# A change to a kernel

A Trainium2 kernel in raw Bass. Each change is traced through the code before it is run; then its result is given, and at the end why.

## The inputs

From the reference program:

~~~python
D_MODEL = 1024
BATCH = 1
SEQ = 512
DEPTH = 2
N_HEADS = 16
N_KV_HEADS = 2
HEAD_DIM = 64
GROUP = N_HEADS // N_KV_HEADS
ROT_DIM = HEAD_DIM // 4
ROPE_THETA = 500000.0
WINDOW = 128
BLOCK = 128
CONV_CH = D_MODEL // 2
CONV_WIDTH = 31
D_FF = -(-(8 * D_MODEL) // (3 * 256)) * 256
EPS = 1e-6
Q_W = N_HEADS * HEAD_DIM
KV_W = N_KV_HEADS * HEAD_DIM
IN_W = Q_W + 2 * KV_W + 2 * CONV_CH + 2 * D_MODEL
SPLITS = tuple(int(s) for s in np.cumsum([Q_W, KV_W, KV_W, CONV_CH, CONV_CH, D_MODEL])[:])
DEPTH_2 = 1
EXPAND = 2
D_MIX = EXPAND * D_MODEL
D_SSD = D_MIX // 2
D_SB = D_MIX - D_SSD
N_SSD_HEADS = D_SSD // HEAD_DIM
N_SB_HEADS = D_SB // HEAD_DIM
SSD_GROUPS = 2
SSD_STATE = 128
CONV_WIDTH_2 = 4
D_CONV = D_SSD + 2 * SSD_GROUPS * SSD_STATE
SSD_CHUNK = 128
SB_BLOCK = 128
D_FF_2 = -(-8 * D_MODEL // (3 * 256)) * 256
N_MOD = 6
IN_SPLITS = [int(s) for s in np.cumsum([D_SSD, D_CONV, N_SSD_HEADS, D_SB, D_SB])]
D_IN_PROJ = IN_SPLITS[-1] + D_SB
def setup_inputs(seed=0):
    out = dict(first_inputs(seed))
    for name, value in second_inputs(seed + 1).items():
        if name != "x":
            out[name + "_2"] = value
    return out
def setup_inputs(seed=0):
    import zlib
    import numpy as np
    out = dict(_drawn_inputs(seed))
    spreads = {}
    factors = {'norm_mix': 4.391,
     'q_norm': 8.0,
     'k_norm': 8.0,
     'sinks': 8.0,
     'conv_b': 2.93,
     'conv_ln_g': 5.027,
     'conv_ln_b': 5.571,
     'norm_ffn': 2.827,
     'b_ada_2': 5.878,
     'norm1_w_2': 8.0,
     'conv_b_2': 64.0,
     'd_skip_2': 200.0,
     'ssd_norm_w_2': 173.07,
     'q_norm_w_2': 80.627,
     'k_norm_w_2': 86.918,
     'norm2_w_2': 22.727}
    for name, (base, spread) in spreads.items():
        noise = np.random.default_rng([zlib.crc32(name.encode()), seed]).standard_normal(out[name].shape)
        drawn = base * np.exp(spread * noise) if base else spread * noise
        out[name] = __import__('jax').numpy.asarray(drawn.astype(out[name].dtype))
    for name, factor in factors.items():
        out[name] = (out[name] * factor).astype(out[name].dtype)
    return out
~~~

## The kernel

This version passes the check below. Parts that the changes do not touch are left out, as marked.

~~~python
import concourse.bass as bass
from concourse import mybir
from contextlib import ExitStack
F32, F32R, BF16 = mybir.dt.float32, mybir.dt.float32r, mybir.dt.bfloat16
ACT, ALU = mybir.ActivationFunctionType, mybir.AluOpType
AX = mybir.AxisListType
P, T, D = 128, 512, 1024
KT = D // P
BLK = T // P
DEPTH = 2
HD, NH = 64, 16
FT = 22
CT, TAPS = 4, 31
# ... lines 14 to 20 stand in the diff
N_CHUNKS = C_BLOCK2 + 127
def columns(spec):
    at, out = 0, {}
# ... lines 24 to 27 left out
LAYER_PARAMS, LAYER_COLS = columns([("norm_mix", KT), ("norm_ffn", KT), ("qk_gain", 9), ("sink", NH),
                                    ("conv_w", CT * TAPS), ("conv_b", CT), ("ln_g", CT), ("ln_b", CT)])
XT = 12
MIX_PARAMS, MIX_COLS = columns([("c", KT), ("b_ada", 48), ("norm1", KT), ("norm2", KT), ("conv_w", XT * 4),
# ... lines 32 to 34 left out
CONSTS, N_CONSTS = columns([("ident", P), ("ones", P), ("halves", 64), ("later", P), ("keep", P), ("swap", P),
                            ("cos", T), ("sin", T)])
def build(nc, x_t, stream, ada, params, consts, masks, spreads, out_t):
    ctx = ExitStack()
    with ctx:
        def sb(name, shape, dt=F32, on=ctx):
            return on.enter_context(nc.sbuf_tensor(name, shape, dt))
        def stage(name):
            return ctx.enter_context(nc.semaphore(name))
# ... lines 44 to 47 left out
        hh, hl = sb("hh", [P, KT, T], F32R), sb("hl", [P, KT, T], F32R)
        raw = sb("raw", [P, RR, D])
        wh, wl = sb("wh", [P, RW, D], F32R), sb("wl", [P, RW, D], F32R)
        tmp = sb("tmp", [P, 6, T])
        par, cst = sb("par", [P, N_PARAMS]), sb("cst", [P, N_CONSTS])
# ... lines 53 to 59 stand in the diff
        mod_gain = sb("mod_gain", [P, 2, KT])
        small = sb("small", [P, 3])
        eps, q_gain, neg_a = small[:, 0:1], small[:, 1:2], small[0:NH, 2:3]
        neg_sink = sb("neg_sink", [P, NH])
        row_max, neg_max, sink_arg = sb("row_max", [P, 2, 4]), sb("neg_max", [P, 2, 4]), sb("sink_arg", [P, 2, 4])
        rms = row_max[:, 0, :]
        touched = row_max[:, 1, 0:1]
        den, sink_exp, rden = sb("den", [P, 2, 4]), sb("sink_exp", [P, 2, 4]), sb("rden", [P, 2, 4])
        with ExitStack() as region:
            q = sb("q", [P, KT, T], F32, region)
            th = sb("th", [P, 2, KT, T], F32, region)
            prob = sb("prob", [P, 2, 4, 2 * P], F32, region)
            prob_t = sb("prob_t", [P, 2, 4, P], F32, region)
            k = sb("k", [P, T], F32, region)
# ... lines 74 to 80 stand in the diff
            ch, cl = sb("ch", [P, CT, T], F32R, region), sb("cl", [P, CT, T], F32R, region)
        with ExitStack() as region:
# ... lines 83 to 107 left out
        bank = ctx.enter_context(nc.psum_tensor("bank", [P, 8, T], F32))
        flat = bank[:, :, :].rearrange("p a t -> p (a t)")
        tmp_flat = tmp[:, :, :].rearrange("p a t -> p (a t)")
        SB_AT, SB_ALL = {0: 0, 1: 512, 3: 896, 2: 1024}, 1280
# ... lines 112 to 116 left out
        params_in, consts_in, tables_in, masks_in = (stage(n) for n in ("params_in", "consts_in", "tables_in", "masks_in"))
# ... lines 118 to 120 left out
        used = stage("used")
        eps_ready = stage("eps_ready")
        consts_ready = stage("consts_ready")
        sq_ready, sq_used = stage("sq_ready"), stage("sq_used")
        root_ready, rstd_ready = stage("root_ready"), stage("rstd_ready")
# ... lines 126 to 133 stand in the diff
        conv_ready, mean_ready, centred, conv_normed = (stage(n) for n in ("conv_ready", "mean_ready", "centred", "conv_normed"))
# ... lines 135 to 148 left out
        y_normed, ssdh_ready, ssdl_ready = (stage(n) for n in ("y_normed", "ssdh_ready", "ssdl_ready"))
# ... lines 150 to 156 stand in the diff
        rms_spread, scaled = stage("rms_spread"), stage("scaled")
        sum_ready = stage("sum_ready")
# ... lines 159 to 162 left out
        def par_l(l, name, j=0, n=1):
            at = l * LAYER_COLS + LAYER_PARAMS[name][0] + j
            return par[:, at:at + n]
        def par_m(name, j=0, n=1, rows=P):
            at = DEPTH * LAYER_COLS + MIX_PARAMS[name][0] + j
            return par[0:rows, at:at + n]
        def cst_of(name):
            at, n = CONSTS[name]
            return cst[:, at:at + n]
        ident, ones, swap, halves = cst_of("ident"), cst_of("ones"), cst_of("swap"), cst_of("halves")
# ... lines 173 to 186 stand in the diff
            return done - 1 if done > SSD_FIRST + SSD_STEP * h // KT else None
# ... lines 188 to 216 left out
        def _(pool):
# ... lines 218 to 229 left out
            def linked(instruction):
                links[0] += 1
# ... lines 232 to 238 stand in the diff
                else:
                    multiplied = linked(nc.gpsimd.tensor_scalar(product, glu[:, 0, j:j + T], w, None, ALU.mult))
                    pool.wait_ge(pool_linked, multiplied)
                    added = linked(nc.gpsimd.tensor_tensor(acc, acc, product, ALU.add))
                if j == TAPS - 1:
                    pool.wait_ge(pool_linked, added)
                    nc.gpsimd.tensor_scalar(acc, acc, 0.5, par_l(l, "conv_b"), ALU.mult, ALU.add).then_inc(pool_conv, 1)
            links = [0]
            done = 0
            for l in range(DEPTH):
# ... lines 249 to 257 stand in the diff
                done = c0 + C_GATE + 16 + RW
            rests(done, N_CHUNKS)
        @block.scalar
        def _(act):
            links = [0]
            def link(instruction):
                links[0] += 1
                instruction.then_inc(act_linked, 1)
                act.wait_ge(act_linked, links[0])
            af = nc.scalar.activation
            n_chunks = N_CHUNKS
            def round_chunk(c, wait_used=True):
                if isinstance(c, int) and c >= n_chunks:
                    return
                return round_slot(c, c % RW, c % RR, 16 * (c // RR + 1), wait_used)
# ... lines 273 to 277 left out
            def square(item, src):
                if item >= 2:
                    act.wait_ge(sq_used, item - 1)
                af(tmp[:, item % 2, :], src, ACT.Square).then_inc(sq_ready, 1)
            def root_of(item, dst, src, mean):
                act.wait_ge(sq_used, item)
                af(dst, src, ACT.Sqrt, bias=eps[0:src.shape[0], :], scale=mean).then_inc(root_ready, 1)
# ... lines 285 to 293 left out
            act.wait_ge(eps_ready, 1)
# ... lines 295 to 304 stand in the diff
                    else:
                        act.wait_ge(x_new, 16 * l - 8 + t + 1)
                    square(s0 + SQ_MIX + t, x[:, t, :])
                    af(hh[:, t, :], x[:, t, :], ACT.Copy, scale=par_l(l, "norm_mix", t)).then_inc(hh_ready, 1)
# ... lines 309 to 326 stand in the diff
                    b = 2 * (g % 2)
                    act.wait_ge(max_ready, 2 * (16 * l + g) + 1)
                    if g >= 2:
# ... lines 330 to 336 stand in the diff
                for g in range(16):
                    n, kv, j = group(g)
# ... lines 339 to 349 left out
                    if g == 13:
                        for t in range(CT):
                            act.wait_ge(centred, CT * l + (t + 1 if t < 3 else CT))
                            af(tmp[:, LN_TMP[t], :], conv[:, t, :], ACT.Square).then_inc(sq_ready, 1)
                    if g == 15:
                        for t in range(CT):
                            act.wait_ge(conv_normed, CT * l + t + 1)
# ... lines 357 to 365 stand in the diff
                                     bank[half, 7, :].rearrange("p (a b) -> p a b", a=4), ACT.Copy).then_inc(pv_out, 1)
# ... lines 367 to 536 left out
        def _(dve):
# ... lines 538 to 540 left out
            def link(instruction):
                links[0] += 1
                instruction.then_inc(dve_linked, 1)
                dve.wait_ge(dve_linked, links[0])
            def invert(dst, src):
                roots[0] += 1
                dve.wait_ge(root_ready, roots[0])
                nc.vector.reciprocal(dst, src).then_inc(rstd_ready, 1)
                dve.wait_ge(rstd_ready, roots[0])
# ... lines 550 to 560 left out
            for l in range(DEPTH):
# ... lines 562 to 572 left out
                if l == 0:
# ... lines 574 to 578 left out
                    nc.vector.tensor_copy(ident_bf[:, :], ident).then_inc(consts_ready, 1)
# ... lines 580 to 632 stand in the diff
# ... lines 633 to 635 left out
                    link(tt(den[:, s, :], den[:, s, :], sink_exp[:, s, :], ALU.add))
# ... lines 637 to 661 stand in the diff
                        dve.wait_ge(mean_ready, l + 1)
# ... lines 663 to 670 stand in the diff
                        dve.wait_ge(conv_ready, (CT - 1) * (l + 1))
                        for t in range(CT):
                            tt(conv[:, t, :], conv[:, t, :], tmp[:, 5, :], ALU.add).then_inc(centred, 1)
                    if g == 15:
                        for t in range(CT):
                            tt(conv[:, t, :], conv[:, t, :], tmp[:, 5, :], ALU.mult).then_inc(conv_normed, 1)
# ... lines 677 to 687 stand in the diff
                        tt(tmp[:, 4, :], conv[:, 0, :], conv[:, 1, :], ALU.add)
                        link(tt(tmp[:, 5, :], conv[:, 2, :], conv[:, 3, :], ALU.add))
                        tt(tmp[:, 5, :], tmp[:, 4, :], tmp[:, 5, :], ALU.add).then_inc(conv_summed, 1)
# ... lines 691 to 702 left out
                def merged_rest(m):
                    dve.wait_ge(mh_ready, KT * l + m + 1)
                    stt(ml[:, m, :], tmp[:, 4 + m % 2, :], 0.5, mh[:, m, :].bitcast(F32), ALU.mult, ALU.subtract).then_inc(ml_ready, 1)
                for m in range(KT):
                    s = m % 2
# ... lines 708 to 714 stand in the diff
                    dve.wait_ge(gated, KT * l + m + 1)
                    tt(tmp[:, 4 + s, :], tmp[:, 2 + s, :], q[:, m, :], ALU.add).then_inc(merged, 1)
# ... lines 717 to 724 left out
                gained_rest(2 * l + 1, KT - 1, par_l(l, "norm_ffn", KT - 1))
                invert(rstd[:, :], root[:, :])
# ... lines 727 to 733 stand in the diff
                        tt(tmp[:, 2 + p, :], bank[:, b, :], rstd[:, :], ALU.mult).then_inc(lin_free, 1)
                        dve.wait_ge(used, i * 4 + (cg + 2 * p + 2))
                        tt(tmp[:, 4 + p, :], bank[:, b + 1, :] if b < 3 else bank[:, 0, :], rstd[:, :], ALU.mult).then_inc(lin_free, 1)
# ... lines 737 to 962 left out
        def _(pe):
            mm = nc.tensor.matmul
            def three(dst, slot, blk, xh, xl, start, stop):
                w = slice(blk * P, blk * P + P)
                mm(dst, wh[:, slot, w], xh, start=start, stop=False)
                mm(dst, wh[:, slot, w], xl, start=False, stop=False)
                return mm(dst, wl[:, slot, w], xh, start=False, stop=stop)
            def tile(c, slot, b, xh, xl, before=lambda kk: None):
                pe.wait_ge(lo_ready, c + 1)
                for kk in range(KT):
                    before(kk)
                    last = three(bank[:, b, :], slot, kk, xh[:, kk, :], xl[:, kk, :], kk == 0, kk == KT - 1)
                last.then_inc(used, 1)
            def sum_squares(item, dst, weights, start, stop):
                pe.wait_ge(sq_ready, item + 1)
                mm(dst, weights, tmp[:, item % 2, :], start=start, stop=stop).then_inc(sq_used, 1)
# ... lines 979 to 984 stand in the diff
                last.then_inc(sum_ready, 1)
                pe.wait_ge(rstd_ready, RB + 1 if n == 0 else RB + 6)
# ... lines 987 to 996 left out
# ... lines 997 to 1062 stand in the diff
                        if i % 2 == 0:
                            mm(bank[:, b + i // 2, :], ident_bf[:, :], win_mask[:, :], start=True, stop=False)
                        c = (i % 2) * 2 * P
# ... lines 1066 to 1094 stand in the diff
                            last = nc.tensor.transpose(bank[:, 4 + w, i * P:i * P + P], prob[:, g % 2, i, w * P:w * P + P], ident)
# ... lines 1096 to 1106 stand in the diff
                    for w in range(1 if n == 0 else 0, 2):
# ... lines 1108 to 1110 left out
                for m in range(KT):
# ... lines 1112 to 1115 left out
                    else:
                        pe.wait_ge(lin_free, m0 + M_CO + m - 3)
# ... lines 1118 to 1124 stand in the diff
                    pe.wait_ge(ml_ready, KT * l + kk + 1)
                pe.wait_ge(lin_free, m0 + M_CO + KT)
                for m in range(KT):
                    if m >= 4:
                        pe.wait_ge(x_new, 16 * l + m - 3)
                    c = c0 + C_WO + m
# ... lines 1131 to 1146 stand in the diff
                        if start and m == 0:
# ... lines 1148 to 1165 left out
            def lin(c, m, before=lambda kk: None):
                pe.wait_ge(lin_free, m - 3)
                tile(c, c % RW, m % 4, hh, hl, before)
# ... lines 1169 to 1397 left out
            with pe.Fori(0, (FT - 2) // RW) as i:
# ... lines 1399 to 1405 stand in the diff
    heads = np.arange(NH * HD).reshape(NH, HD)
    pairs = np.stack([heads[:NH // 2], heads[NH // 2:]], axis=1).reshape(-1)
    def tiles(w):
        kt, nt = w.shape[0] // P, w.shape[1] // P
        return w.reshape(kt, P, nt, P).transpose(2, 1, 0, 3).reshape(nt, P, kt * P)
    def weave(a, b):
        return np.stack([a, b], axis=1).reshape(-1, P, D)
    def col(v):
        return v.reshape(-1, P).T
    chunks, cols = [], []
    for l in range(DEPTH):
        w = f["w_in"][l]
        at = np.cumsum([0, NH * HD, P, P, CT * P, CT * P, D, D])
# ... lines 1419 to 1425 stand in the diff
        cols += [col(f["norm_mix"][l]), col(f["norm_ffn"][l]), two(f["k_norm"][l]), np.repeat(two(f["q_norm"][l]), 8, axis=1),
# ... lines 1427 to 1430 left out
    at = np.cumsum([0, D, XT * P, NH, D, D, D])
    wz, wxbc, wdt, wq, wk, wv = (w[:, a:b] for a, b in zip(at[:-1], at[1:]))
# ... lines 1433 to 1475 left out
    row, tile_, at = np.arange(32)[:, None, None], np.arange(16)[None, :, None], i[None, None, :]
    spreads = (row == 2 * tile_ + (at >= HD)).astype(np.float32)
# ... lines 1478 to 1493 left out
~~~

## The check

Each version is built for the chip and then run in the instruction-level simulator with its race detector on. The run must end, and the outputs must be finite and agree with the reference within bounds. A version can fail by a data race, a semaphore race, a deadlock, NaN or inf, wrong values, a read of memory that it has not written, or a refusal by the build. The simulator fills memory that was never written with NaN and refuses most reads of bytes that still belong to an earlier tile. The race detector takes semaphore waits and drains, with what follows from them, as order. Queue order serves between TensorE's matmuls and transposes, except in the row-tile case below; on another engine it does not order a compute instruction's write after an earlier compute instruction's read, whatever the distance. It also counts as data races, when nothing orders them, two engines on one PSUM bank and 32-partition quadrant, reads included; two matmuls from different row tiles of one tiling mode into one bank and quadrant; and two Pool instructions in which different Q7 cores both read or both write the same 16 partitions, the cores being counted from each operand's start partition. A wait on an engine's compute instruction covers its earlier compute instructions. Most reads of SBUF or PSUM bytes last written under another tensor's name are refused, padding included.

## Change 1, to the kernel above

~~~diff
--- before.py
+++ after.py
@@ -14,7 +14,7 @@
 EPS = 1e-6
 NEG = -1.0e30
 RW, RR = 4, 2
-C_K, C_Q, C_V, C_U, C_GATE, C_CO, C_WO, C_GU, C_DN = 0, 1, 9, 10, 18, 34, 38, 46, 90
+C_U, C_K, C_Q, C_V, C_GATE, C_CO, C_WO, C_GU, C_DN = 0, 8, 9, 17, 18, 34, 38, 46, 90
 C_LAYER = 112
 B_XBC, B_DT, B_Z, B_V, B_Q, B_K, B_WO, B_GU, B_DN = 0, 12, 13, 21, 29, 37, 45, 61, 105
 C_BLOCK2 = C_LAYER * DEPTH
@@ -53,7 +53,6 @@
         win_mask, diag_mask = sb("win_mask", [P, 2 * 2 * P], BF16), sb("diag_mask", [P, P], BF16)
         ident_bf = sb("ident_bf", [P, P], BF16)
         rstd, root = sb("rstd", [P, T]), sb("root", [P, T])
-        rstd_h = root[0:32, :]
         rstd_q, rstd_k = root[0:NH, :], rstd[0:NH, :]
         cond = sb("cond", [P, KT])
         mod = sb("mod", [P, 48])
@@ -74,7 +73,8 @@
             v_t, v = sb("v_t", [P, T], F32, region), sb("v", [P, BLK, P], F32, region)
             glu = sb("glu", [P, CT, T + TAPS - 1], F32, region)
             conv = sb("conv", [P, CT, T], F32, region)
-            spread_w = sb("spread_w", [32, 9, P], F32, region)
+            q_floor, k_root, k_rstd = (sb(n, [P, w], F32, region) for n, w in (("q_floor", BLK), ("k_root", 2 * BLK), ("k_rstd", 2 * BLK)))
+            q_root, q_scale, q_minus = (sb(n, [P, BLK * NH], F32, region) for n in ("q_root", "q_scale", "q_minus"))
         with ExitStack() as region:
             mh, ml = sb("mh", [P, KT, T], F32R, region), sb("ml", [P, KT, T], F32R, region)
             sb("pad_gate_a", [P, KT, T], F32, region)
@@ -126,8 +126,8 @@
         hh_ready, hl_ready = stage("hh_ready"), stage("hl_ready")
         x_new = stage("x_new")
         lin_free = stage("lin_free")
-        rb_ready, qk_normed, swap_ready, qk_ready = (stage(n) for n in ("rb_ready", "qk_normed", "swap_ready", "qk_ready"))
-        half_tanh, glu_ready, vt_turned, v_ready = (stage(n) for n in ("half_tanh", "glu_ready", "vt_turned", "v_ready"))
+        k_wide, k_spread, k_swapped, k_ready, q_swapped = (stage(n) for n in ("k_wide", "k_spread", "k_swapped", "k_ready", "q_swapped"))
+        half_tanh, glu_ready, vt_turned = (stage(n) for n in ("half_tanh", "glu_ready", "vt_turned"))
         scores_ready, max_ready, exp_ready, probs_ready = (stage(n) for n in ("scores_ready", "max_ready", "exp_ready", "probs_ready"))
         turned, turned_out, pv_ready, pv_out = (stage(n) for n in ("turned", "turned_out", "pv_ready", "pv_out"))
         gate_free, gate_tanh = stage("gate_free"), stage("gate_tanh")
@@ -150,7 +150,6 @@
         spread2_in, rb2_ready, qk2_normed, v2_turned, v2_out = (stage(n) for n in ("spread2_in", "rb2_ready", "qk2_normed", "v2_turned", "v2_out"))
         logit_ready, score_out, abs_ready, log1p_ready, soft_ready, cum_ready, arg_ready, weight_ready, o_ready, oh_ready, ol_ready = (
             stage(n) for n in ("logit_ready", "score_out", "abs_ready", "log1p_ready", "soft_ready", "cum_ready", "arg_ready", "weight_ready", "o_ready", "oh_ready", "ol_ready"))
-        spread_in = stage("spread_in")
         pool_linked, pool_conv = stage("pool_linked"), stage("pool_conv")
         mean_out, gated = stage("mean_out"), stage("gated")
         conv_summed, ln_summed = stage("conv_summed"), stage("ln_summed")
@@ -173,14 +172,19 @@
         cos, sin = cst_of("cos"), cst_of("sin")
         later, keep = cst_of("later"), cst_of("keep")
         SQ_MIX, SQ_QK, SQ_LN, SQ_FFN, SQ_LAYER = 0, 8, 17, 21, 29
-        M_LAYER, M_QKV, M_U, M_CO, M_GU = 70, 0, 10, 18, 26
-        CB, MB, SB, RB = C_BLOCK2, DEPTH * M_LAYER, DEPTH * SQ_LAYER, 4 * DEPTH
+        M_U, M_K, M_KSPREAD, M_KSWAP, M_V, M_VT, M_CO, M_GU, M_LAYER = 0, 8, 12, 15, 26, 28, 29, 37, 81
+        M_Q = [9, 10, 13, 16, 18, 20, 22, 24]
+        M_SWAP = [11, 14, 17, 19, 21, 23, 25, 27]
+        EARLY_GATES = 2
+        ROOTS = 5
+        KSUM, QSUM = 4, 16
+        CB, MB, SB, RB = C_BLOCK2, DEPTH * M_LAYER, DEPTH * SQ_LAYER, ROOTS * DEPTH
         M_XBC, M_DT, M_Z, M_SQ, M_OUT = 0, 12, 13, 21, 37
         S_NORM1, S_SSD, S_HEADS, S_NORM2 = 0, 8, 16, 32
         N1, N2 = 2 * DEPTH, 2 * DEPTH + 1
         XN = 16 * DEPTH
         SSD_FIRST, SSD_STEP = 2, 3
-        TAP_STEPS = 12
+        TAPS_U, TAPS_Q = [0, 0, 3, 4, 4, 4], [5, 5, 5, 6, 7, 7, 7, 7]
         LN_TMP = [0, 1, 4, 5]
         def ssd_tile_done(h):
             done = SSD_FIRST + SSD_STEP * (h + 1) // KT
@@ -232,7 +236,7 @@
                 instruction.then_inc(pool_linked, 1)
                 return links[0]
             def tap(l, j):
-                w, acc, product = par_l(l, "conv_w", j), conv[:, 0, :], tmp[:, j % 2, :]
+                w, acc, product = par_l(l, "conv_w", j), conv[:, 0, :], th[:, 0, 6 + j % 2, :]
                 if j == 0:
                     pool.wait_ge(glu_ready, CT * l + 1)
                     added = linked(nc.gpsimd.tensor_scalar(acc, glu[:, 0, 0:T], w, None, ALU.mult))
@@ -249,9 +253,10 @@
                 c0 = l * C_LAYER
                 rests(done, c0 + C_U + 2 + RW)
                 n = 0
-                for c in range(c0 + C_U + 2, c0 + C_GATE + 16):
+                for i in range(C_U + 2, C_GATE + 16):
+                    c = c0 + i
                     rest(c + RW, (c + RW) % RW, (c + RW) % RR)
-                    for _ in range(1 if c < c0 + C_GATE else 2 + (c - c0) % 2):
+                    for _ in range((i + 1) % 2 if i < C_K else 1 if i < C_GATE + EARLY_GATES else 2):
                         if n < TAPS:
                             tap(l, n)
                             n += 1
@@ -295,10 +300,7 @@
             af(cond[:, :], par_m("c", 0, KT), ACT.Silu).then_inc(cond_ready, 1)
             round_chunk(0, False)
             for l in range(DEPTH):
-                c0, s0 = l * C_LAYER, l * SQ_LAYER
-                if l:
-                    act.wait_ge(used, c0)
-                act.dma_start(spread_w[:, :, :], spreads[:, 0:9, :]).then_inc(spread_in, 16)
+                c0, m0, s0 = l * C_LAYER, l * M_LAYER, l * SQ_LAYER
                 for t in range(KT):
                     if l == 0:
                         act.wait_ge(x_in[t // 2], 16)
@@ -309,18 +311,34 @@
                     if l == 0 and t in (3, 5, 7):
                         round_chunk((t - 1) // 2, False)
                 root_of_sum(2 * l + 1)
-                for i in range(9):
-                    act.wait_ge(used, c0 + C_K + i + 1)
-                    round_chunk(c0 + C_K + i + RW)
-                    act.wait_ge(lin_free, l * M_LAYER + M_QKV + i + 1)
-                    square(s0 + SQ_QK + i, k[:, :] if i == 0 else q[:, i - 1, :])
-                root_of(s0 + SQ_QK + 9, root[0:32, :], bank[0:32, 5, :], 1.0 / HD)
-                round_chunk(c0 + C_V + RW)
                 for t in range(CT):
                     round_chunk(c0 + C_U + 2 * t + RW)
-                    act.wait_ge(lin_free, l * M_LAYER + M_U + 2 * t + 1)
+                    act.wait_ge(lin_free, m0 + M_U + 2 * t + 1)
                     af(tmp[:, 2 + t % 2, :], tmp[:, 2 + t % 2, :], ACT.Tanh, scale=0.5).then_inc(half_tanh, 1)
                     round_chunk(c0 + C_U + 2 * t + 1 + RW)
+                act.wait_ge(used, c0 + C_K + 1)
+                round_chunk(c0 + C_K + RW)
+                act.wait_ge(lin_free, m0 + M_K + 1)
+                square(s0 + SQ_QK, k[:, :])
+                for t in range(KT):
+                    act.wait_ge(used, c0 + C_Q + t + 1)
+                    square(s0 + SQ_QK + 1 + t, bank[:, M_Q[t] % 4, :])
+                    round_chunk(c0 + C_Q + t + RW)
+                    if t == 0:
+                        root_of(s0 + SQ_QK + 1, k_root[:, :], bank[:, 4, KSUM:KSUM + 2 * BLK], 1.0 / HD)
+                round_chunk(c0 + C_V + RW)
+                act.wait_ge(sq_used, s0 + SQ_QK + 9)
+                for n in range(BLK):
+                    last = af(q_root[:, n * NH:n * NH + NH], bank[:, 4, QSUM + n * NH:QSUM + n * NH + NH], ACT.Sqrt, bias=q_floor[:, n:n + 1])
+                last.then_inc(root_ready, 1)
+                def gate(g):
+                    act.wait_ge(gate_free, 16 * l + g + 1)
+                    if g == 14:
+                        act.wait_ge(pool_conv, l + 1)
+                    af(th[:, 1 - g // 8, g % 8, :], tmp[:, 2 + g % 2, :], ACT.Tanh, scale=0.5).then_inc(gate_tanh, 1)
+                    round_chunk(c0 + C_GATE + g + RW)
+                for g in range(EARLY_GATES):
+                    gate(g)
                 def exps(g):
                     n, kv, j = group(g)
                     lo = P if n == 0 else 0
@@ -330,7 +348,8 @@
                         act.wait_ge(turned, 16 * l + g - 1)
                     for i in range(4):
                         af(prob[:, g % 2, i, lo:], bank[:, b + i // 2, (i % 2) * 2 * P + lo:(i % 2 + 1) * 2 * P], ACT.Exp,
-                           bias=neg_max[:, g % 2, i:i + 1], scale=HD ** -0.5, accum_out=den[:, g % 2, i:i + 1])
+                           bias=neg_max[:, g % 2, i:i + 1], scale=q_scale[:, n * NH + 2 * (4 * j + i) + kv:n * NH + 2 * (4 * j + i) + kv + 1],
+                           accum_out=den[:, g % 2, i:i + 1])
                     act.wait_ge(max_ready, 2 * (16 * l + g) + 2)
                     af(sink_exp[:, g % 2, :], sink_arg[:, g % 2, :], ACT.Exp).then_inc(exp_ready, 1)
                 exps(0)
@@ -357,9 +376,8 @@
                             af(conv[:, t, :], conv[:, t, :], ACT.Silu, bias=par_l(l, "ln_b", t), scale=par_l(l, "ln_g", t)).then_inc(silu_ready, 1)
                             act.wait_ge(silu_ready, CT * l + t + 1)
                             af(ch[:, t, :], conv[:, t, :], ACT.Copy).then_inc(ch_ready, 1)
-                    act.wait_ge(gate_free, 16 * l + g + 1)
-                    af(th[:, 1 - g // 8, g % 8, :], tmp[:, 2 + g % 2, :], ACT.Tanh, scale=0.5).then_inc(gate_tanh, 1)
-                    round_chunk(c0 + C_GATE + g + RW)
+                    if g + EARLY_GATES < 16:
+                        gate(g + EARLY_GATES)
                     act.wait_ge(pv_ready, 16 * l + g + 1)
                     half = slice(HD * kv, HD * kv + HD)
                     af(q[half, 4 * j:4 * j + 4, n * P:n * P + P],
@@ -580,53 +598,94 @@
                     dve.wait_ge(consts_ready, 1)
                 link(ts(neg_sink[:, :], par_l(l, "sink", 0, NH), -1.0, None, ALU.mult))
                 link(nc.vector.memset(glu[:, :, 0:TAPS - 1], 0.0))
+                dve.wait_ge(sum_ready, 2 * l + 1)
+                ts(q_floor[:, :], bank[:, 5, 0:BLK], HD * EPS / D, HD * EPS * EPS, ALU.mult, ALU.add)
                 invert(rstd[:, :], root[:, :])
-                for i in range(9):
-                    dve.wait_ge(used, c0 + C_K + i + 1)
-                    tt(k[:, :] if i == 0 else q[:, i - 1, :], bank[:, (m0 + M_QKV + i) % 4, :], rstd[:, :], ALU.mult).then_inc(lin_free, 1)
-                dve.wait_ge(used, c0 + C_V + 1)
-                tt(v_t[:, :], bank[:, (m0 + M_QKV + 9) % 4, :], rstd[:, :], ALU.mult).then_inc(lin_free, 1)
-                invert(rstd_h, root[0:32, :])
-                def norm(i):
-                    dst = k[:, :] if i == 0 else q[:, i - 1, :]
-                    dve.wait_ge(rb_ready, 9 * l + i + 1)
-                    stt(dst, dst, par_l(l, "qk_gain", i), bank[:, 4 + i % 2, :], ALU.mult, ALU.mult).then_inc(qk_normed, 1)
-                def rotate(i):
-                    dst = k[:, :] if i == 0 else q[:, i - 1, :]
-                    if i:
-                        dve.wait_ge(qk_ready, 9 * l + i)
-                    dve.wait_ge(swap_ready, 9 * l + i + 1)
-                    link(tt(tmp[:, 4, :], bank[:, 6 + i % 2, :], sin, ALU.mult))
-                    link(tt(dst, dst, cos, ALU.mult))
-                    tt(dst, dst, tmp[:, 4, :], ALU.add).then_inc(qk_ready, 1)
+                own = [(t, j) for t in range(1, CT) for j in range(TAPS)]
+                tapped = [0]
+                def taps(n):
+                    for t, j in own[tapped[0]:tapped[0] + n]:
+                        w, acc = par_l(l, "conv_w", t * TAPS + j), bank[:, 4 + t, :]
+                        if j == 0:
+                            link(ts(acc, glu[:, t, 0:T], w, None, ALU.mult))
+                        else:
+                            link(stt(acc, glu[:, t, j:j + T], w, acc, ALU.mult, ALU.add))
+                        if j == TAPS - 1:
+                            ts(conv[:, t, :], acc, 0.5, par_l(l, "conv_b", t), ALU.mult, ALU.add).then_inc(conv_ready, 1)
+                    tapped[0] += n
                 for t in range(CT):
-                    ma = m0 + M_U + 2 * t
+                    ma = M_U + 2 * t
                     dve.wait_ge(used, c0 + C_U + 2 * t + 1)
                     if t >= 2:
                         dve.wait_ge(glu_ready, CT * l + t - 1)
                     tt(tmp[:, 2 + t % 2, :], bank[:, ma % 4, :], rstd[:, :], ALU.mult).then_inc(lin_free, 1)
-                    if t == 0:
-                        dve.wait_ge(vt_turned, l + 1)
-                        nc.vector.tensor_copy(v[:, :, :], bank[:, 6, :].rearrange("p (a b) -> p a b", a=BLK)).then_inc(v_ready, 1)
-                    norm(2 * t)
-                    if t:
-                        rotate(2 * t - 1)
+                    if t >= 2:
+                        dve.wait_ge(glu_ready, CT * l + t)
+                        taps(TAPS_U[2 * t - 2])
                     dve.wait_ge(used, c0 + C_U + 2 * t + 2)
+                    if t == 1:
+                        dve.wait_ge(glu_ready, CT * l + 1)
                     tt(tmp[:, 5, :], bank[:, (ma + 1) % 4, :], rstd[:, :], ALU.mult).then_inc(lin_free, 1)
                     dve.wait_ge(half_tanh, CT * l + t + 1)
-                    dve.wait_ge(lin_free, ma + 2)
+                    dve.wait_ge(lin_free, m0 + ma + 2)
                     stt(glu[:, t, TAPS - 1:], tmp[:, 2 + t % 2, :], 1.0, tmp[:, 5, :], ALU.add, ALU.mult).then_inc(glu_ready, 1)
-                    norm(2 * t + 1)
-                    rotate(2 * t)
-                norm(8)
-                rotate(7)
+                    if t >= 2:
+                        taps(TAPS_U[2 * t - 1])
+                dve.wait_ge(used, c0 + C_K + 1)
+                tt(k[:, :], bank[:, M_K % 4, :], rstd[:, :], ALU.mult).then_inc(lin_free, 1)
+                dve.wait_ge(glu_ready, CT * l + CT)
+                taps(6)
+                def turned_q(t):
+                    dve.wait_ge(q_swapped, KT * l + t + 1)
+                    dve.wait_ge(lin_free, m0 + M_Q[t] + 1)
+                    tt(q[:, t, :], q[:, t, :], bank[:, M_SWAP[t] % 4, :], ALU.subtract).then_inc(lin_free, 1)
+                for t in range(KT):
+                    dve.wait_ge(used, c0 + C_Q + t + 1)
+                    if t >= 2:
+                        dve.wait_ge(q_swapped, KT * l + t - 1)
+                    gain = par_l(l, "qk_gain", 1 + t)
+                    stt(tmp[:, 4 + t % 2, :], bank[:, M_Q[t] % 4, :], gain, sin, ALU.mult, ALU.mult)
+                    stt(q[:, t, :], bank[:, M_Q[t] % 4, :], gain, cos, ALU.mult, ALU.mult).then_inc(lin_free, 1)
+                    if t:
+                        turned_q(t - 1)
+                    if t == 1:
+                        invert(k_rstd[:, :], k_root[:, :])
+                        nc.vector.tensor_copy(tmp[:, 2, :].rearrange("p (a b) -> p a b", b=HD), k_rstd[:, :].unsqueeze(2).to_broadcast([P, 2 * BLK, HD])).then_inc(k_wide, 1)
+                        dve.wait_ge(k_spread, l + 1)
+                        dve.wait_ge(lin_free, m0 + M_K + 1)
+                        stt(k[:, :], k[:, :], par_l(l, "qk_gain", 0), bank[:, M_KSPREAD % 4, :], ALU.mult, ALU.mult).then_inc(lin_free, 1)
+                    if t == 2:
+                        dve.wait_ge(k_swapped, l + 1)
+                        tt(tmp[:, 3, :], bank[:, M_KSWAP % 4, :], sin, ALU.mult).then_inc(lin_free, 1)
+                        link(tt(k[:, :], k[:, :], cos, ALU.mult))
+                        tt(k[:, :], k[:, :], tmp[:, 3, :], ALU.add).then_inc(k_ready, 1)
+                    taps(TAPS_Q[t])
+                dve.wait_ge(used, c0 + C_V + 1)
+                tt(v_t[:, :], bank[:, M_V % 4, :], rstd[:, :], ALU.mult).then_inc(lin_free, 1)
+                turned_q(KT - 1)
+                taps(5)
+                dve.wait_ge(vt_turned, l + 1)
+                nc.vector.tensor_copy(v[:, :, :], bank[:, M_VT % 4, :].rearrange("p (a b) -> p a b", a=BLK)).then_inc(lin_free, 1)
+                def gate(g, b):
+                    dve.wait_ge(used, c0 + C_GATE + g + 1)
+                    if g >= 2:
+                        dve.wait_ge(gate_tanh, 16 * l + g - 1)
+                    tt(tmp[:, 2 + g % 2, :], bank[:, b, :], rstd[:, :], ALU.mult).then_inc(gate_free, 1)
+                gate(0, (M_SWAP[6]) % 4)
+                invert(q_scale[:, :], q_root[:, :])
+                ts(q_minus[:, :], q_scale[:, :], -1.0, None, ALU.mult)
+                taps(5)
+                gate(1, M_V % 4)
+                taps(len(own) - tapped[0])
                 def maxima(g):
                     n, kv, j = group(g)
                     lo, b, s = (P if n == 0 else 0), 2 * (g % 2), g % 2
                     h0 = 8 * kv + 4 * j
                     dve.wait_ge(scores_ready, 16 * l + g + 1)
                     link(nc.vector.reduce_max(row_max[:, s, :], bank[:, b:b + 2, :].rearrange("p a (c d) -> p (a c) d", c=2)[:, :, lo:], AX.X))
-                    stt(neg_max[:, s, :], row_max[:, s, :], -HD ** -0.5, neg_sink[:, h0:h0 + 4], ALU.mult, ALU.min).then_inc(max_ready, 1)
+                    minus = q_minus[:, n * NH:n * NH + NH].rearrange("p (t c) -> p t c", c=2)[:, 4 * j:4 * j + 4, kv]
+                    link(tt(row_max[:, s, :], row_max[:, s, :], minus, ALU.mult))
+                    tt(neg_max[:, s, :], row_max[:, s, :], neg_sink[:, h0:h0 + 4], ALU.min).then_inc(max_ready, 1)
                     dve.wait_ge(max_ready, 2 * (16 * l + g) + 1)
                     tt(sink_arg[:, s, :], par_l(l, "sink", h0, 4), neg_max[:, s, :], ALU.add).then_inc(max_ready, 1)
                 def normalise(g):
@@ -637,25 +696,10 @@
                     link(nc.vector.reciprocal(rden[:, s, :], den[:, s, :]))
                     w = 2 * P - lo
                     tt(prob[:, s, :, lo:], prob[:, s, :, lo:], rden[:, s, :].unsqueeze(2).to_broadcast([P, 4, w]), ALU.mult).then_inc(probs_ready, 1)
-                own = [(t, j) for t in range(1, CT) for j in range(TAPS)]
-                def taps(g, part):
-                    at = 2 * g + part
-                    if at >= 2 * TAP_STEPS:
-                        return
-                    for t, j in own[len(own) * at // (2 * TAP_STEPS):len(own) * (at + 1) // (2 * TAP_STEPS)]:
-                        w = par_l(l, "conv_w", t * TAPS + j)
-                        if j == 0:
-                            link(ts(conv[:, t, :], glu[:, t, 0:T], w, None, ALU.mult))
-                        else:
-                            link(stt(conv[:, t, :], glu[:, t, j:j + T], w, conv[:, t, :], ALU.mult, ALU.add))
-                        if j == TAPS - 1:
-                            ts(conv[:, t, :], conv[:, t, :], 0.5, par_l(l, "conv_b", t), ALU.mult, ALU.add).then_inc(conv_ready, 1)
                 def gate_attention(m):
                     dve.wait_ge(gate_tanh, 16 * l + 8 + m + 1)
                     stt(q[:, m, :], th[:, 1, m, :], 1.0, q[:, m, :], ALU.add, ALU.mult).then_inc(gated, 1)
                 maxima(0)
-                rotate(8)
-                dve.wait_ge(glu_ready, CT * l + CT)
                 normalise(0)
                 for g in range(16):
                     if g == 13:
@@ -663,8 +707,6 @@
                         ts(tmp[:, 5, :], bank[:, 6, :], -1.0 / (CT * P), None, ALU.mult).then_inc(mean_out, 1)
                     if g < 15:
                         maxima(g + 1)
-                    taps(g, 0)
-                    if g < 15:
                         normalise(g + 1)
                     if g == 13:
                         dve.wait_ge(mean_out, l + 1)
@@ -677,11 +719,8 @@
                         dve.wait_ge(pv_out, 16 * l + 15)
                         for m in range(KT // 2):
                             gate_attention(m)
-                    dve.wait_ge(used, c0 + C_GATE + g + 1)
-                    if g >= 2:
-                        dve.wait_ge(gate_tanh, 16 * l + g - 1)
-                    tt(tmp[:, 2 + g % 2, :], bank[:, 6, :], rstd[:, :], ALU.mult).then_inc(gate_free, 1)
-                    taps(g, 1)
+                    if g + EARLY_GATES < 16:
+                        gate(g + EARLY_GATES, 6)
                     if g == 12:
                         dve.wait_ge(pool_conv, l + 1)
                         dve.wait_ge(conv_ready, (CT - 1) * (l + 1))
@@ -708,7 +747,7 @@
                     if m < KT // 2:
                         gate_attention(m + KT // 2)
                     dve.wait_ge(used, c0 + C_CO + m // 2 + 1)
-                    stt(tmp[:, 2 + s, :], th[:, 0, m, :], 1.0, bank[:, (m0 + M_CO + m) % 4, :], ALU.add, ALU.mult).then_inc(lin_free, 1)
+                    stt(tmp[:, 2 + s, :], th[:, 0, m, :], 1.0, bank[:, (M_CO + m) % 4, :], ALU.add, ALU.mult).then_inc(lin_free, 1)
                     if m:
                         merged_rest(m - 1)
                     dve.wait_ge(lin_free, m0 + M_CO + m + 1)
@@ -727,7 +766,7 @@
                 cg, mg, pg = c0 + C_GU, m0 + M_GU, l * FT
                 with dve.Fori(0, FT // 2) as i:
                     for p in range(2):
-                        b = (mg + 2 * p) % 4
+                        b = (M_GU + 2 * p) % 4
                         dve.wait_ge(used, i * 4 + (cg + 2 * p + 1))
                         if l:
                             dve.wait_ge(al_ready, i * 2 + (pg + p - 1))
@@ -979,6 +1018,12 @@
             def sum_of_squares(last_item):
                 pe.wait_ge(sq_used, last_item + 1)
                 mm(bank[:, 4, :], ones, root[:, :], start=True, stop=True).then_inc(sum_ready, 1)
+            def sum_both_ways(last_item):
+                pe.wait_ge(sq_used, last_item + 1)
+                mm(bank[:, 4, :], ones, root[:, :], start=True, stop=True)
+                for b in range(BLK):
+                    last = mm(bank[:, 5, b:b + 1], root[:, b * P:b * P + P], ones[:, 0:1], start=True, stop=True)
+                last.then_inc(sum_ready, 1)
             def spread_rms(n):
                 for b in range(BLK):
                     last = mm(bank[:, 4, b:b + 1], root[:, b * P:b * P + P], ones[:, 0:1], start=True, stop=True)
@@ -997,66 +1042,71 @@
             for l in range(DEPTH):
                 c0, m0, s0 = l * C_LAYER, l * M_LAYER, l * SQ_LAYER
                 def lin(c, m, before=lambda kk: None):
-                    if m - m0 >= 4:
-                        pe.wait_ge(lin_free, m - 3)
+                    if m >= 4:
+                        pe.wait_ge(lin_free, m0 + m - 3)
                     elif l:
-                        pe.wait_ge(x_new, 16 * l - 8 + m % 4 + 1)
-                        if m % 4 == 0:
+                        pe.wait_ge(x_new, 16 * l - 8 + m + 1)
+                        if m == 0:
                             pe.wait_ge(mod_ready, l)
                     tile(c, c % RW, m % 4, hh, hl, before)
                 def with_inputs(kk):
                     pe.wait_ge(hl_ready, 16 * l + kk + 1)
                 def head_sums(i):
-                    if i == 0 and l:
-                        pe.wait_ge(x_new, 16 * l)
-                    sum_squares(s0 + SQ_QK + i, bank[0:32, 5, :], halves[:, 30 - 2 * i:62 - 2 * i], i == 0, i == 8)
+                    pe.wait_ge(sq_ready, s0 + SQ_QK + i + 1)
+                    for n in range(BLK):
+                        at = KSUM + 2 * n if i == 0 else QSUM + n * NH + 2 * (i - 1)
+                        last = mm(bank[:, 4, at:at + 2], tmp[:, (s0 + SQ_QK + i) % 2, n * P:n * P + P], halves[:, 30:32], start=True, stop=True)
+                    last.then_inc(sq_used, 1)
+                def swap_q(t):
+                    pe.wait_ge(lin_free, m0 + max(M_SWAP[t] - 3, M_Q[t] + 1))
+                    mm(bank[:, M_SWAP[t] % 4, :], swap, tmp[:, 4 + t % 2, :], start=True, stop=True).then_inc(q_swapped, 1)
                 if l:
                     modulation(l - 1)
-                lin(c0 + C_K, m0, with_inputs)
+                lin(c0 + C_U, M_U, with_inputs)
                 if l:
-                    pe.wait_ge(x_new, 16 * l - 3)
-                sum_of_squares(s0 + SQ_MIX + KT - 1)
-                for i in range(1, 9):
-                    lin(c0 + C_K + i, m0 + i)
-                    head_sums(i - 1)
-                lin(c0 + C_V, m0 + 9)
-                head_sums(8)
-                def spread(i):
-                    if i == 0:
-                        pe.wait_ge(rstd_ready, ROOT_QK[l])
-                        pe.wait_ge(spread_in, 16 * (l + 1))
-                    if i >= 2:
-                        pe.wait_ge(qk_normed, 9 * l + i - 1)
-                    mm(bank[:, 4 + i % 2, :], spread_w[:, i, :], rstd_h, start=True, stop=True).then_inc(rb_ready, 1)
-                def swapped(i):
-                    if i == 0 and l == 0:
-                        pe.wait_ge(tables_in, 16)
-                    pe.wait_ge(qk_normed, 9 * l + i + 1)
-                    if i >= 2:
-                        pe.wait_ge(qk_ready, 9 * l + i - 1)
-                    mm(bank[:, 6 + i % 2, :], swap, k[:, :] if i == 0 else q[:, i - 1, :], start=True, stop=True).then_inc(swap_ready, 1)
-                for t in range(8):
-                    lin(c0 + C_U + t, m0 + M_U + t)
-                    if t == 0:
-                        pe.wait_ge(lin_free, m0 + M_U)
-                        for b in range(BLK):
-                            last = nc.tensor.transpose(bank[:, 6, b * P:b * P + P], v_t[:, b * P:b * P + P], ident)
-                        last.then_inc(vt_turned, 1)
-                    spread(t)
-                    if t:
-                        if t == 1:
-                            pe.wait_ge(v_ready, l + 1)
-                        swapped(t - 1)
+                    pe.wait_ge(x_new, 16 * l - 2)
+                sum_both_ways(s0 + SQ_MIX + KT - 1)
+                for t in range(1, 2 * CT):
+                    lin(c0 + C_U + t, M_U + t)
+                lin(c0 + C_K, M_K)
+                lin(c0 + C_Q, M_Q[0])
+                pe.wait_ge(root_ready, ROOTS * l + 1)
+                head_sums(0)
+                if l == 0:
+                    pe.wait_ge(tables_in, 16)
+                for t in range(1, KT):
+                    lin(c0 + C_Q + t, M_Q[t])
+                    head_sums(t)
+                    swap_q(t - 1)
+                    if t == 1:
+                        pe.wait_ge(k_wide, l + 1)
+                        pe.wait_ge(lin_free, m0 + M_KSPREAD - 3)
+                        for n in range(BLK):
+                            last = mm(bank[:, M_KSPREAD % 4, n * P:n * P + P], tmp[:, 2, n * P:n * P + P], ident, start=True, stop=True)
+                        last.then_inc(k_spread, 1)
+                    if t == 2:
+                        pe.wait_ge(lin_free, m0 + M_KSPREAD + 1)
+                        mm(bank[:, M_KSWAP % 4, :], swap, k[:, :], start=True, stop=True).then_inc(k_swapped, 1)
+                lin(c0 + C_V, M_V)
+                head_sums(KT)
+                swap_q(KT - 1)
+                pe.wait_ge(lin_free, m0 + M_SWAP[6] + 1)
+                tile(c0 + C_GATE, (c0 + C_GATE) % RW, M_SWAP[6] % 4, hh, hl)
+                pe.wait_ge(lin_free, m0 + M_V + 1)
+                for b in range(BLK):
+                    last = nc.tensor.transpose(bank[:, M_VT % 4, b * P:b * P + P], v_t[:, b * P:b * P + P], ident)
+                last.then_inc(vt_turned, 1)
+                tile(c0 + C_GATE + 1, (c0 + C_GATE + 1) % RW, M_V % 4, hh, hl)
                 def scores(g):
                     n, kv, j = group(g)
                     half, lo, b = slice(HD * kv, HD * kv + HD), (P if n == 0 else 0), 2 * (g % 2)
                     if g == 0:
                         pe.wait_ge(consts_ready, 1)
-                        pe.wait_ge(tables_in, 16)
-                        pe.wait_ge(qk_ready, 9 * l + 5)
+                        pe.wait_ge(k_ready, l + 1)
                         pe.wait_ge(lin_free, m0 + M_CO)
+                        pe.wait_ge(gate_free, 16 * l + 1)
                     if g == 1:
-                        pe.wait_ge(qk_ready, 9 * l + 9)
+                        pe.wait_ge(gate_free, 16 * l + 2)
                     if g >= 2:
                         pe.wait_ge(exp_ready, 16 * l + g - 1)
                     for i in range(4):
@@ -1066,29 +1116,25 @@
                         last = mm(bank[:, b + i // 2, c + lo:c + 2 * P], q[half, 4 * j + i, n * P:n * P + P],
                                   k[half, (n - 1) * P + lo:n * P + P], start=False, stop=i % 2 == 1)
                     last.then_inc(scores_ready, 1)
-                spread(8)
-                swapped(7)
                 scores(0)
-                swapped(8)
+                pe.wait_ge(conv_ready, (CT - 1) * (l + 1))
+                tile(c0 + C_GATE + 2, (c0 + C_GATE + 2) % RW, 6, hh, hl)
+                pe.wait_ge(root_ready, ROOTS * l + 3)
                 for g in range(16):
                     n, kv, j = group(g)
                     half = slice(HD * kv, HD * kv + HD)
                     if g < 15:
                         scores(g + 1)
-                    if g == 0:
-                        tile(c0 + C_GATE, (c0 + C_GATE) % RW, 6, hh, hl)
                     if g == 13:
                         pe.wait_ge(conv_summed, l + 1)
-                        pe.wait_ge(gate_free, 16 * l + g)
+                        pe.wait_ge(gate_free, 16 * l + g + EARLY_GATES)
                         mm(bank[:, 6, :], ones, tmp[:, 5, :], start=True, stop=True).then_inc(mean_ready, 1)
                     if g == 14:
                         pe.wait_ge(sq_used, s0 + SQ_LN + CT)
-                        pe.wait_ge(gate_free, 16 * l + g)
+                        pe.wait_ge(gate_free, 16 * l + 16)
                         mm(bank[:, 6, :], ones, tmp[:, LN_TMP[0], :], start=True, stop=True).then_inc(ln_summed, 1)
                     pe.wait_ge(probs_ready, 16 * l + g + 1)
-                    if g == 0:
-                        pe.wait_ge(v_ready, l + 1)
-                    else:
+                    if g:
                         pe.wait_ge(turned_out, 16 * l + g)
                     for w in range(1 if n == 0 else 0, 2):
                         for i in range(4):
@@ -1096,11 +1142,10 @@
                     last.then_inc(turned, 1)
                     if g == 13:
                         pe.wait_ge(mean_out, l + 1)
-                    if g == 14:
-                        pe.wait_ge(root_ready, ROOT_QK[l] + 1)
-                    if g >= 1:
-                        pe.wait_ge(gate_free, 16 * l + g)
-                        tile(c0 + C_GATE + g, (c0 + C_GATE + g) % RW, 6, hh, hl)
+                    if 1 <= g < 16 - EARLY_GATES:
+                        pe.wait_ge(gate_free, 16 * l + g + EARLY_GATES)
+                        c = c0 + C_GATE + g + EARLY_GATES
+                        tile(c, c % RW, 6, hh, hl)
                     pe.wait_ge(turned_out, 16 * l + g + 1)
                     if g >= 1:
                         pe.wait_ge(pv_out, 16 * l + g)
@@ -1118,7 +1163,7 @@
                     for kk in range(CT):
                         if m == 0:
                             pe.wait_ge(cl_ready, CT * l + kk + 1)
-                        last = three(bank[:, (m0 + M_CO + m) % 4, :], c % RW, (m % 2) * CT + kk, ch[:, kk, :], cl[:, kk, :], kk == 0, kk == CT - 1)
+                        last = three(bank[:, (M_CO + m) % 4, :], c % RW, (m % 2) * CT + kk, ch[:, kk, :], cl[:, kk, :], kk == 0, kk == CT - 1)
                     if m % 2:
                         last.then_inc(used, 1)
                 def with_merged(kk):
@@ -1131,16 +1176,16 @@
                     tile(c, c % RW, m % 4, mh, ml, with_merged if m == 0 else lambda kk: None)
                 cg, mg = c0 + C_GU, m0 + M_GU
                 for s in range(4):
-                    pe.wait_ge(x_new, 16 * l + 4 + (mg + s) % 4 + 1)
-                    tile(cg + s, (cg + s) % RW, (mg + s) % 4, hh, hl,
+                    pe.wait_ge(x_new, 16 * l + 4 + (M_GU + s) % 4 + 1)
+                    tile(cg + s, (cg + s) % RW, (M_GU + s) % 4, hh, hl,
                          (lambda kk: pe.wait_ge(hl_ready, 16 * l + 8 + kk + 1)) if s == 0 else lambda kk: None)
                     if s == 0:
                         sum_of_squares(s0 + SQ_FFN + KT - 1)
                 with pe.Fori(1, FT // 2) as i:
                     for s in range(4):
                         pe.wait_ge(lin_free, i * 4 + (mg + s - 3))
-                        tile(i * 4 + (cg + s), (cg + s) % RW, (mg + s) % 4, hh, hl)
-                pe.wait_ge(root_ready, ROOT_QK[l] + 2)
+                        tile(i * 4 + (cg + s), (cg + s) % RW, (M_GU + s) % 4, hh, hl)
+                pe.wait_ge(root_ready, ROOTS * l + 5)
                 def down(c, slot, at, start, stop, banks_free=None):
                     pe.wait_ge(lo_ready, c + 1)
                     for m in [4, 5, 6, 7, 0, 1, 2, 3] if start else range(KT):
@@ -1399,7 +1444,6 @@
                 for s in range(RW):
                     down(i * RW + (cd + 1 + s), (cd + 1 + s) % RW, bass.ts(i * RW + (1 + s), T), False, False)
             down(cd + FT - 1, (cd + FT - 1) % RW, bass.ts(FT - 1, T), False, True)
-ROOT_QK = [2, 6]
 def arrange(inputs):
     import numpy as np
     f = {name: np.asarray(a) for name, a in inputs.items()}
@@ -1419,7 +1463,7 @@
         wq, wk, wv, wu, wug, wga, wgb = (w[:, a:b] for a, b in zip(at[:-1], at[1:]))
         co = tiles(f["w_conv_out"][l][:, pairs]).reshape(4, 2, P, CT * P).transpose(0, 2, 1, 3).reshape(4, P, D)
         gu = f["w_gate_up"][l]
-        chunks += [tiles(wk), tiles(wq[:, pairs]), tiles(wv), weave(tiles(wug), tiles(wu)), tiles(wga[:, pairs]), tiles(wgb[:, pairs]),
+        chunks += [weave(tiles(wug), tiles(wu)), tiles(wk), tiles(wq[:, pairs]), tiles(wv), tiles(wga[:, pairs]), tiles(wgb[:, pairs]),
                    co, tiles(f["w_out"][l][pairs]), weave(tiles(gu[:, :FT * P]), tiles(gu[:, FT * P:])),
                    f["w_down"][l].reshape(FT, P, D)]
         two = lambda g: np.concatenate([g, g])[:, None]
~~~

### Trace

1. Hunks, in order.
 - Chunk order becomes U, K, Q, V, gates. `spread_w`, `rstd_h` and `spread_in` go. `q_floor`, `k_root`, `k_rstd`, `q_root`, `q_scale`, `q_minus` arrive.
 - Semaphores: `k_wide`, `k_spread`, `k_swapped`, `k_ready`, `q_swapped` replace `rb_ready`, `qk_normed`, `swap_ready`, `qk_ready`, `v_ready`.
 - Constants: the `M_*` bank sequence, `ROOTS = 5`, `KSUM`, `QSUM`, the tap counts, `EARLY_GATES = 2`.
 - Pool: tap products move to `th[:, 0, 6 + j % 2, :]`, with a new tap rate.
 - ACT: U first. The K square reads SBUF, the Q squares read `bank[:, M_Q[t] % 4, :]`. Two roots read bank 4. `q_scale` enters the exps.
 - DVE: taps accumulate in banks 5 to 7, with new rotation, new K normalisation and early gates.
 - PE: `sum_both_ways` (banks 4, 5), `head_sums` into bank 4, swaps, K spread, early gate tiles, new waits.
 - The `CO` and `GU` banks drop `m0`. `arrange` reorders chunks.

2. Does the `lin_free` count match the indices? DVE increments: U gives 0..7 and K gives 8. At t=0, Q0 is 9. At t=1, Q1 is 10, `turned_q(0)` 11, K spread 12. At t=2: 13, 14, 15. At t=3: 16, 17. The last trip, t=7, gives 24, 25. Then V is 26, `turned_q(7)` 27 and v 28. CO is 29..36 and GU 37..80. These are exactly `M_Q`, `M_SWAP`, `M_V`, `M_VT`, and `M_LAYER` = 81. The count closes.

3. Do the PE writes wait for the previous reader of the bank? `lin` waits `m0 + m - 3`, so item m-4 is freed. K spread (12, bank 0) waits for 9, so K at item 8 is freed. K swap (15, bank 3) waits for 13, which covers item 11. Gate 0 goes to bank 1 after 26, when item 25 is freed. Vt goes to bank 0 after 27, which covers item 24 and the `v_t` write. Gate 1 goes to bank 2 after item 26. These close against DVE reads.

4. The Q squares now make ACT a reader of those banks as well. Is PE's reuse ordered after ACT? Q2 (item 13, bank 1) follows `head_sums(1)` on PE, which waits `sq_ready, s0 + SQ_QK + 2`, the square of Q0. That square is therefore finished, and PE reuse closes by that wait.

5. Are the ACT read and the DVE reads of one Q bank ordered between themselves? For t=0, l=0, `M_Q[0] % 4` = 1.
 - ACT: `act.wait_ge(used, c0 + C_Q + t + 1)` (used ≥ 10), then `square(s0 + SQ_QK + 1 + t, bank[:, M_Q[t] % 4, :])`. Inside, `square` waits only `sq_used, item - 1`, an increment from DVE for older squares. The preceding ACT wait that covers the newest DVE work is `lin_free, m0 + M_K + 1` = 9, which the K multiply meets before either Q0 `stt`.
 - DVE: `dve.wait_ge(used, c0 + C_Q + t + 1)` (used ≥ 10), then two `stt` reading `bank[:, M_Q[t] % 4, :]`. No wait on `sq_ready` or `sq_used` that covers the square of Q0 precedes them.
 Both engines are released by the same `used` increment and both read bank 1 on all 128 partitions.

6. Does a later trip gain an order through another engine? At t=4 (bank 2) DVE waits `q_swapped, KT*l + 3`. That is `swap_q(2)`, which follows `head_sums(3)` on PE, so it covers the square of Q2, not of Q4. ACT at t=4 waits `sq_used` ≥ s0+SQ_QK+4, which comes from `head_sums(3)` on PE. That sits before `swap_q(2)` and behind `lin(Q3)` with lin_free ≥ 13. It says nothing of DVE's Q4 reads. At t=7 (bank 0) DVE waits `q_swapped` 6, which covers the square of Q5, not of Q7. No trip is ordered. The Trainium skill's page "PSUM — Partial Sum Buffer" states that a ScalarE read together with a VectorE read on one bank × quadrant raises the collision error, and the check counts reads too. This is a data race in every trip.

7. Is the bank 4 read of the K root ordered against PE? ACT's order at t=0 is: square of Q0 (item SQ_QK+1), `round_chunk`, then `root_of(s0 + SQ_QK + 1, k_root[:, :], bank[:, 4, KSUM:KSUM + 2 * BLK], ...)`. PE after `head_sums(0)` does `lin(c0 + C_Q + 1, M_Q[1])`, then `head_sums(1)`, whose wait is sq_ready ≥ s0+SQ_QK+2. The Q0 square meets that wait, and it is issued before the root read. The `lin` waits are lin_free ≥ 7 and a `lo_ready` for chunk 10, which is rounded four chunks ahead. PE waits only `root_ready, ROOTS * l + 1` here, the RMS root, and not +2. So PE writes columns 16, 17 of bank 4 while ACT may read columns 4 to 11. Disjoint columns do not help, since a collision goes by bank and quadrant. This is a second race.

8. Does the Q root close? ACT waits `sq_used, s0 + SQ_QK + 9`, the last `head_sums`. Later PE use of bank 4 in `turned` waits `root_ready, ROOTS * l + 3`. That one closes.

9. DVE taps in banks 5 to 7: is PE clear of them? `sum_both_ways` writes bank 5 before `sum_ready`, and DVE waits `sum_ready, 2 * l + 1`. Gate 2 into bank 6 waits `conv_ready, (CT - 1) * (l + 1)`, after the last tap reads. The `turned` and PV writes to banks 5 and 7 come later on PE. They close.

10. Is there a cycle at the K spread? DVE at t=1 sends lin_free 11, then waits `q_swapped` 1. PE has `lin(Q1)`, `head_sums(1)` and `swap_q(0)` needing lin_free ≥ 10, already sent. Then `k_wide`, sent by DVE after the root, releases the spread. No cycle. At `scores(0)`, `gate_free` 1 and lin_free 29 are both sent by DVE before `maxima(0)`. No cycle.

11. Values and the new tensors: `q_floor` = HD·EPS·(sum/D + EPS) makes 1/sqrt(S + floor) equal the RMS scale times HD^-0.5, so the exp scale is right. `q_minus` is linked through `invert` and written before use. Space shrinks: `spread_w` took 9·128·4 = 4608 bytes, while the new tensors take 16 + 32 + 32 + 768 = 848. Pool's `th[:, 0, 6..7]` is guarded on ACT by `g == 14` waiting `pool_conv`.

12. Weighing: no deadlock, build refusal or unwritten read appears in the printed lines. The unordered ACT and DVE reads of bank 1 at Q0 of layer 0 come first and hold whatever the schedule. The bank 4 overlap of the K root with `head_sums(1)` follows. The forecast is a data race by PSUM bank conflict.

Verdict before the run: it fails with a data race (chance of passing: 4 in 100).

### Result

The version failed with a data race.

~~~text
PsumBankConflict: PSUM bank conflict (core 0): DVE READ(bank) and the earlier Activation READ(bank) both use PSUM bank 1, partitions 0-31, and nothing orders them: the earlier instruction is Activation instruction #41 and engine DVE is only synchronized with Activation instructions through #37.
Prior Instruction I-583 : ACT Activation wait:S[sq_used]>=8 out=[dt.float32@tmp_set+512:[[3072, 128], [1, 512]]] in=[dt.float32@bank_set+512:[[4096, 128], [1, 512]], 0, 1, 0] func=ActivationFunctionType.Square  update:S[sq_ready]++1
Current Instruction I-2969 : DVE TensorScalarPtr wait:S[used]>=10 out=[dt.float32@tmp_set+2048:[[3072, 128], [1, 512]]] in=[dt.float32@bank_set+512:[[4096, 128], [1, 512]], dt.float32@par_set+17:[[506, 128], [1, 1]], dt.float32@cst_set+1216:[[1728, 128], [1, 512]]] op0=AluOpType.mult reverse0=False op1=AluOpType.mult reverse1=False apply_transpose=False is_tensor_scalar_addr=False is_scalar_tensor_tensor=True is_tensor_tensor_scan=False negate_second_output=False 
~~~

## Trying a fix

Steps 5 and 6 found this. The Activation square of Q0 (#41, waiting `sq_used` >= 8) and the DVE `stt` waiting `used` >= 10 read bank 1; DVE is synchronised only through #37. Step 7's bank 4 overlap is mended too.

~~~diff
--- before.py
+++ after.py
@@ -599,4 +599,5 @@
                 link(ts(neg_sink[:, :], par_l(l, "sink", 0, NH), -1.0, None, ALU.mult))
                 link(nc.vector.memset(glu[:, :, 0:TAPS - 1], 0.0))
+                s0 = l * SQ_LAYER
                 dve.wait_ge(sum_ready, 2 * l + 1)
                 ts(q_floor[:, :], bank[:, 5, 0:BLK], HD * EPS / D, HD * EPS * EPS, ALU.mult, ALU.add)
@@ -644,4 +645,5 @@
                     if t >= 2:
                         dve.wait_ge(q_swapped, KT * l + t - 1)
+                    dve.wait_ge(sq_ready, s0 + SQ_QK + t + 2)
                     gain = par_l(l, "qk_gain", 1 + t)
                     stt(tmp[:, 4 + t % 2, :], bank[:, M_Q[t] % 4, :], gain, sin, ALU.mult, ALU.mult)
@@ -1054,4 +1056,6 @@
                 def head_sums(i):
                     pe.wait_ge(sq_ready, s0 + SQ_QK + i + 1)
+                    if i == 1:
+                        pe.wait_ge(root_ready, ROOTS * l + 2)
                     for n in range(BLK):
                         at = KSUM + 2 * n if i == 0 else QSUM + n * NH + 2 * (i - 1)
~~~

The square of Q tile t brings `sq_ready` to s0 + SQ_QK + t + 2, so both DVE reads follow it and their `lin_free` also covers ACT. `head_sums(1)` now follows the K root, which needs only `head_sums(0)`. Neither wait forms a cycle in the printed lines. `s0` is set locally for DVE. The remaining risk is a later fault, for instance in the second block, whose `MB` moved. Chance of passing: 77 in 100.

The patched version passed the check.

The run confirms the patch; it was not run on a chip. It cures the fault by ordering DVE's reads after ACT's square and gives up their overlap; `head_sums(1)` likewise no longer overlaps the K root. No run tested that second wait alone. "needs only `head_sums(0)`" is too strong, since the root also stands behind ACT's square of Q0 and `round_chunk`. The added `s0 = l * SQ_LAYER` uses printed names only; whether DVE had an `s0` before it stands in left-out lines.

## Why change 1 failed

The deciding rule is the check's: two engines on one bank and quadrant with nothing ordering them, reads included. Before the change the squares read SBUF `q` and `k` behind `lin_free`, so among ACT and DVE only DVE read the Q and K tiles in their banks. "PSUM — Partial Sum Buffer" measured such reads on trn2: error 1004 and mostly wrong data. A chip would be harmed when the reads overlap, which is likely as one increment releases both; not run.

The trace in hindsight. The forecast was right, and steps 5 and 6 decided it.

Step 11 is false in "`q_minus` is linked through `invert`": `invert` orders the write of `q_scale`. The `ts` that writes `q_minus` comes after it with no link, and the linked operations of the following `taps(5)` cover it.

Step 7 is short in "PE writes columns 16, 17": with n = 0 to 3, `head_sums(1)` writes 16, 17, 32, 33, 48, 49, 64 and 65.

Its second race, the K root read of bank 4 against `head_sums(1)`, is not in the reported message. The patched version closes it with a wait for `root_ready` ≥ `ROOTS * l + 2`, but its pass does not show that the race would have been reported. The failing run settles Q0 of layer 0; the later trips stay unreported.

To carry over. When a change moves an engine's read from an SBUF copy to the PSUM bank and quadrant that another engine also reads, look for waits that order the two readers, directly or through another engine. One shared `used` increment releases both and orders neither, and disjoint columns of a bank, as in bank 4, do not help.
